# A change to a kernel

A Trainium2 kernel in raw Bass. Each change is traced through the code before it is run; then its result is given, and at the end why.

## The inputs

From the reference program:

~~~python
D_MODEL = 1024
BATCH = 1
SEQ = 1024
DEPTH = 1
GRID_W = 64
CTX_LEN = 256
RET_HEADS = 4
RET_DV = D_MODEL // (2 * RET_HEADS)
RET_DK = RET_DV // 2
HG_HEADS = 4
HG_DV = D_MODEL // (2 * HG_HEADS)
HG_DK = HG_DV
RET_QK_W = RET_HEADS * RET_DK
RET_V_W = RET_HEADS * RET_DV
HG_K_W = HG_HEADS * HG_DK
HG_V_W = HG_HEADS * HG_DV
PROJ_WIDTHS = (RET_QK_W, RET_QK_W, RET_V_W, RET_V_W, HG_K_W, HG_K_W, HG_K_W, HG_V_W, HG_V_W)
PROJ_W = sum(PROJ_WIDTHS)
CHUNK = 64
ROPE_BASE = 10000.0
EPS = 1e-6
N_EXPERTS = 32
TOP_K = 4
D_FF = D_MODEL
SWIGLU_LIMIT = 7.0
SWIGLU_ALPHA = 1.702
MOE_BLOCK = 128
kernel_name = "hybrid_retention_hgrn2_moe_dit"
_drawn_inputs = setup_inputs
def setup_inputs(seed: int = 0) -> dict:
    key = jax.random.key(seed)
    ks = jax.random.split(key, 20)
    f32 = jnp.float32
    sd = D_MODEL ** -0.5
    nrm = lambda k, s: jax.random.normal(k, s, f32)
    return {
        "x": nrm(ks[0], (BATCH, SEQ, D_MODEL)),
        "c": nrm(ks[1], (BATCH, D_MODEL)),
        "ctx": nrm(ks[2], (BATCH, CTX_LEN, D_MODEL)),
        "c_ctx": nrm(ks[3], (D_MODEL,)),
        "w_ada": nrm(ks[4], (DEPTH, D_MODEL, 6 * D_MODEL)) * sd,
        "b_ada": nrm(ks[5], (DEPTH, 6 * D_MODEL)) * 0.02,
        "norm_mix_w": 1.0 + 0.02 * nrm(ks[6], (DEPTH, D_MODEL)),
        "norm_ffn_w": 1.0 + 0.02 * nrm(ks[7], (DEPTH, D_MODEL)),
        "w_in": nrm(ks[8], (DEPTH, D_MODEL, PROJ_W)) * sd,
        "w_out": nrm(ks[9], (DEPTH, D_MODEL, D_MODEL)) * sd,
        "hg_lb": nrm(ks[10], (DEPTH + 1, 2, HG_K_W)) * 0.5,
        "hg_norm_w": 1.0 + 0.02 * nrm(ks[11], (DEPTH, HG_DV)),
        "router_w": nrm(ks[12], (DEPTH, D_MODEL, N_EXPERTS)) * sd,
        "router_b": nrm(ks[13], (DEPTH, N_EXPERTS)) * 0.01,
        "w1": nrm(ks[14], (DEPTH, N_EXPERTS, D_MODEL, 2 * D_FF)) * sd,
        "b1": nrm(ks[15], (DEPTH, N_EXPERTS, 2 * D_FF)) * 0.02,
        "w2": nrm(ks[16], (DEPTH, N_EXPERTS, D_FF, D_MODEL)) * (D_FF ** -0.5),
        "b2": nrm(ks[17], (DEPTH, N_EXPERTS, D_MODEL)) * 0.02,
        "norm_final_w": 1.0 + 0.02 * nrm(ks[18], (D_MODEL,)),
    }
def setup_inputs(seed=0):
    import zlib
    import numpy as np
    out = dict(_drawn_inputs(seed))
    spreads = {}
    factors = {'hg_lb': 2.714,
     'hg_norm_w': 2.982,
     'router_b': 2.855,
     'b1': 6.587,
     'b2': 8.0,
     'norm_final_w': 2.874}
    for name, (base, spread) in spreads.items():
        noise = np.random.default_rng([zlib.crc32(name.encode()), seed]).standard_normal(out[name].shape)
        drawn = base * np.exp(spread * noise) if base else spread * noise
        out[name] = jnp.asarray(drawn.astype(out[name].dtype))
    for name, factor in factors.items():
        out[name] = (out[name] * factor).astype(out[name].dtype)
    return out
~~~

## The kernel

This version passes the check below. Parts that the changes do not touch are left out, as marked.

~~~python
from contextlib import ExitStack
from itertools import accumulate
import math
import numpy as np
import concourse.bass as bass
from concourse import mybir
F32 = mybir.dt.float32
F32R = mybir.dt.float32r
U32 = mybir.dt.uint32
I32 = mybir.dt.int32
ALU = mybir.AluOpType
ACT = mybir.ActivationFunctionType
AX = mybir.AxisListType
P = 128
D = 1024
KT = D // P
CTX, SEQ = 256, 1024
CT, LT = CTX // P, SEQ // P
NT = CT + LT
# ... lines 20 to 24 left out
NE = 32
TOPK = 4
EPS = 1e-6
CAP = 256
LIMIT = 7.0
GLU_MAX = LIMIT / (1.0 + math.exp(-1.702 * LIMIT))
PARTS = SEQ // CAP
UNITS = NE + TOPK * SEQ // CAP
SLOTS = 4
WSLOT = 2048
# ... lines 35 to 40 left out
def constants():
    p = np.arange(P)
    f = np.float32
    out = {"ident": np.eye(P, dtype=f)}
# ... lines 45 to 73 left out
    e, part = np.arange(NE)[:, None], CAP * np.arange(PARTS)[None]
    out["unit_ids"] = np.concatenate([0 * e + np.arange(UNITS)[None], e, 0 * e + part, e * SEQ + part], 1).astype(f)
# ... lines 76 to 78 left out
class Steps:
    def __init__(self, engine, sem, base=0):
        self.engine, self.sem, self.base, self.n = engine, sem, base, 0
    def did(self, ins):
        self.n += 1
        ins.then_inc(self.sem, 1)
        return self.n
    def wait(self, n=None):
        self.engine.wait_ge(self.sem, self.base + (self.n if n is None else n))
    def link(self, ins):
        self.did(ins)
        self.wait()
class Machine:
    def __init__(self, nc, ctx):
        self.nc, self.ctx, self.sem_ctx, self.sems = nc, ctx, ctx, []
    def sb(self, name, shape, dt=F32):
        return self.ctx.enter_context(self.nc.sbuf_tensor(name, shape, dt))
# ... lines 96 to 99 left out
    def ps(self, name, shape=(P, 512), dt=F32):
        return self.ctx.enter_context(self.nc.psum_tensor(name, list(shape), dt))
    def sem(self, name):
        self.sems.append(self.sem_ctx.enter_context(self.nc.semaphore(name)))
        return self.sems[-1]
    def stage(self, keep):
        self.sem_ctx, self.sems, self.stale = ExitStack(), [], keep["stale"].sems
        old = keep["stale"]
        keep["stale"] = self
        self.ctx.callback(old.sem_ctx.close)
        return self
    def clear_stale(self, g):
        for x in self.stale:
            g.sem_clear(x)
def modulate(nc, m, dram, keep):
    with ExitStack() as ctx:
        t = Machine(nc, ctx).stage(keep)
        TURNS = 3
        xt = t.sb("xt", [P, NT, D])
        wa = [t.sb(f"wa{k}", [P, WSLOT]) for k in range(KT)]
        rows = t.sb("rows", [48, P])
        cols = t.sb("cols", [P, 48])
        scs = t.sb("scs", [P, 2, KT])
        square = t.sb("square", [P, D])
        ms = t.sb("ms", [P, NT])
        rstd = t.sb("rstd", [P, NT])
# ... lines 126 to 137 stand in the diff
        eps_set = t.sem("eps_set")
        squared = t.sem("squared")
        root_ready = t.sem("root_ready")
        normed = t.sem("normed")
        turned = t.sem("turned")
        evacuated = t.sem("evacuated")
        cols_turned = t.sem("cols_turned")
        cols_ready = t.sem("cols_ready")
# ... lines 146 to 159 stand in the diff
        @block.sync
        def _(sp):
            sp.dma_start(ident[:], dram["ident"]).then_inc(keep["const_in"], 16)
            sp.dma_start(rows[0:16, :], dram["b_ada"][0, 0:2 * D].rearrange("(r p) -> r p", p=P)).then_inc(c_in, 16)
            sp.dma_start(rows[16:24, :], dram["norm_mix_w"][0].rearrange("(r p) -> r p", p=P)).then_inc(c_in, 16)
            sp.dma_start(rows[24:40, :], dram["hg_lb"].rearrange("a b (r p) -> (a b r) p", p=P)).then_inc(c_in, 16)
            sp.dma_start(sc[:, 0, :], dram["c"][0].rearrange("(p k) -> p k", k=KT)).then_inc(c_in, 16)
            sp.dma_start(sc[:, 1, :], dram["c_ctx"].rearrange("(p k) -> p k", k=KT)).then_inc(c_in, 16)
            w = dram["w_ada"][0].rearrange("(p k) n -> p k n", k=KT)
            def load_x(i):
                src = dram["ctx"][0] if i < CT else dram["x"][0]
                r = i if i < CT else i - CT
                sp.dma_start(xt[:, i, :], src[r * P:(r + 1) * P, :]).then_inc(x_in[i], 16)
            for k in range(KT):
                sp.dma_start(wa[k][:], w[:, k, 0:WSLOT]).then_inc(w_ada_in[k], 16)
                for i in range(2 * k, min(2 * k + 2, NT)):
                    load_x(i)
            for half in range(2):
                load_value_weights(sp, dram, keep, half)
# ... lines 179 to 183 left out
        def _(act):
            def evacuate(i):
                for b in range(2):
                    n = 2 * i + b
                    act.wait_ge(turned, n + 1)
                    act.activation(uT[:, 4 * b:4 * b + 4, i * P:(i + 1) * P], tp[n % TURNS][:].rearrange("p (k t) -> p k t", k=4), ACT.Copy).then_inc(evacuated, 1)
            act.wait_ge(c_in, 80)
            act.activation(scs[:], sc[:], ACT.Sigmoid).then_inc(silu_part, 1)
            act.wait_ge(lb_part, 1)
            act.activation(lb[:], lbd[:], ACT.Sigmoid).then_inc(keep["lb_ready"], 1)
            act.wait_ge(eps_set, 1)
            for i in range(NT):
                act.wait_ge(x_in[i], 16)
                if i:
                    act.wait_ge(squared, i)
                act.activation(square[:], xt[:, i, :], ACT.Square, accum_out=ms[:, i:i + 1]).then_inc(squared, 1)
                act.wait_ge(squared, i + 1)
                act.activation(rstd[:, i:i + 1], ms[:, i:i + 1], ACT.Sqrt, scale=1.0 / D, bias=eps[:]).then_inc(root_ready, 1)
                if i >= 2:
# ... lines 203 to 255 stand in the diff
        def _(pe):
            pe.wait_ge(keep["const_in"], 16)
            pe.wait_ge(c_in, 80)
# ... lines 259 to 266 stand in the diff
                for b in range(2):
                    n = 2 * i + b
                    if n >= TURNS:
                        pe.wait_ge(evacuated, n - TURNS + 1)
# ... lines 271 to 277 stand in the diff
                    mm.then_inc(rows_done, 1)
# ... lines 279 to 294 stand in the diff
    at = h * P + (O_ZF, O_ZB, O_HQ)[i]
    sp.dma_start(keep["h_W"][n % 2], dram["w_in"][0].rearrange("(k p) n -> p k n", p=P)[:, :, at:at + P]).then_inc(keep["h_w_in"][n % 2], 16)
def load_value_weights(sp, dram, keep, half):
    w = dram["w_in"][0].rearrange("(k p) n -> p k n", p=P)[:, half * (KT // 2):(half + 1) * (KT // 2), O_HV:O_HV + 512]
    sp.dma_start(keep["slots"][2 + half][:].rearrange("p (k n) -> p k n", k=KT // 2), w).then_inc(keep["hv_w_in"][half], 16)
def hgrn2(nc, m, dram, keep):
    with ExitStack() as ctx:
        t = Machine(nc, ctx).stage(keep)
        HT = LT // 2
        HALF_TILE = LEVELS[0]
        HN = HT * P
        NL = len(LEVELS)
        DIFF = 8 * (NL - 1)
        NF, FB = len(FINE), 2 * FINE[0]
        KH = KT // 2
        GROUPS, PAIR = 8, 2 * P
        EARLY_FIRST = 2
        FIRST_ROWS = 4
        row_of = lambda x: NT - EARLY + (x + EARLY - 4) % EARLY
        slots, slots_r, uT, ulo, uhi, ident = keep["slots"], keep["slots_r"], keep["uT"], keep["uT_r"], keep["uhi"], keep["ident"]
# ... lines 315 to 325 left out
        assert B_at + 12 * HN + 4 * HT * STEP <= keep["rqk_at"] + 4 * NT * HEADS * P
# ... lines 327 to 329 left out
        ktok0 = t.sb("h_ktok", [P, NT, P])
# ... lines 331 to 349 left out
        val = t.sb("h_val", [P, NT, P])
        total = t.sb("h_total", [P, 2, NT])
# ... lines 352 to 373 left out
        pj = [t.ps(f"h_pj{i}") for i in range(2)]
        ps = [t.ps(f"h_ps{i}") for i in range(4)]
        po = t.ps("h_po")
        tb = [t.ps("h_tb"), po]
        ups = ps + tb
# ... lines 379 to 381 left out
        picked st_ready o_done squared mean_ready root_ready o_ready early_high early_low rows_done rows_taken""".split()
        S = {x: t.sem("h_" + x) for x in names}
# ... lines 384 to 393 left out
        def values_out(e):
            for i in range(4):
                e.wait_ge(v_out[i], 16 * ((NT - i + 3) // 4))
# ... lines 397 to 414 left out
        def ahead_pieces(h):
            return tuple((x[:].rearrange("p (i n) -> p i n", n=STEP), part) for x, part in ((aheadA, slice(0, AN)), (aheadB[h % 2], slice(AN, N))))
# ... lines 417 to 427 left out
        def gate_bank(x):
            return ps[x % 4] if x < LT else pj[x % 2]
# ... lines 430 to 432 left out
        def _(sp):
# ... lines 434 to 470 left out
            sp.dma_start(nw[:], dram["hg_norm_w"].to_broadcast((P, P))).then_inc(S["const_in"], 16)
# ... lines 472 to 474 left out
            for x in range(FIRST_ROWS, NT - 2):
                store_values(x)
            load_gate_weights(0)
            for x in range(NT - 2, NT):
# ... lines 479 to 506 left out
        def _(pe):
            def values(x, which):
                tok = slice(x * P, (x + 1) * P)
                out = ps[x % 4]
# ... lines 511 to 544 left out
            def output_gates(x):
# ... lines 546 to 548 left out
                elif x < 4:
                    pe.wait_ge(S["v_copied"], NT)
# ... lines 551 to 562 left out
            def early_rows(x):
                if x < 2:
                    pe.wait_ge(S["q_ready"], 2 * HEADS - 1 + x)
                else:
                    pe.wait_ge(S["rows_taken"], x - 1)
# ... lines 568 to 576 left out
                mm.then_inc(S["rows_done"], 1)
            def turn_keys(h, n):
# ... lines 579 to 585 left out
                for i in range(min(4, NT - 4 * g)):
                    c = 4 * g + i
                    tt = pe.transpose(tb[n % 2][:, i * P:(i + 1) * P], kdec[d][:, c * P:(c + 1) * P], ident[:])
                tt.then_inc(S["turned"], 1)
            def updates(h):
# ... lines 591 to 594 left out
                for n in range(6):
                    d, g = divmod(n, 3)
                    pe.wait_ge(S["ktok_ready"], 6 * h + n + 1)
                    for i in range(min(4, NT - 4 * g)):
# ... lines 599 to 601 left out
            def scores(h, j):
                half, i = divmod(j, HT)
                out = ps[j % 4]
# ... lines 605 to 640 left out
            def keep_warm(bank, n):
                for _ in range(n):
                    pe.matmul(bank[:, 0:P], ident[:], ident[:], start=True, stop=True)
            keep_warm(ps[3], 14)
# ... lines 645 to 652 left out
            for x in range(FIRST_ROWS, NT - 2):
# ... lines 654 to 656 left out
            for x in range(NT - 2, NT):
# ... lines 658 to 668 left out
            for h in range(HEADS):
# ... lines 670 to 696 left out
                if more:
                    for n in range(6):
                        turn_keys(h + 1, n)
                        if n in (0, 3):
                            keep_warm(ps[0], 10 if n == 0 else 5)
# ... lines 702 to 710 left out
                else:
                    keep_warm(ps[0], 16)
        @block.scalar
        def _(act):
            def high_rows(x):
# ... lines 716 to 718 left out
                act.activation(uhi[:, :, tok], uT[:, :, tok], ACT.Copy).then_inc(S["u_high"], 1)
            def high_values(half):
                act.wait_ge(keep["hv_w_in"][half], 16)
                act.activation(vhi[half][:], slots[2 + half][:], ACT.Copy).then_inc(S["vw_high"], 1)
            def high_chunk(n):
                act.wait_ge(w_in[n % 2], 16 * (n // 2 + 1))
                act.activation(Whi[n % 2], W[n % 2], ACT.Copy).then_inc(S["cw_high"], 1)
            def high_gates(pair):
                act.wait_ge(gw_in[pair], 16)
                act.activation(g_hi[pair][:], g_raw[pair][:], ACT.Copy).then_inc(S["gw_high"], 1)
            def high_early(half):
                act.wait_ge(keep["p_w_in"][half], 16)
                act.wait_ge(S["u_done"], 6 * HEADS)
                act.activation(early_hi[half][:], slots[half][:], ACT.Copy).then_inc(S["early_high"], 1)
            def value(x):
# ... lines 734 to 736 left out
                act.activation(vout[x % 4][:], ps[x % 4][:], ACT.Copy).then_inc(S["v_copied"], 1)
            def output_gate(x):
# ... lines 739 to 741 left out
                act.activation(gout[x % 2][:], gate_bank(x)[:, 0:PAIR], ACT.Copy).then_inc(S["g_copied"], 1)
            def copy_z(h, i):
# ... lines 744 to 751 left out
                act.activation(to, pj[i % 2][:, 0:z - a], ACT.Copy).then_inc(S["z_copied"], 1)
            def logs(h):
# ... lines 754 to 761 left out
                for d in range(2):
                    act.wait_ge(S["z_sig"], 4 * h + 2 * d + 2)
                    for (x, _), (to, _), (ahead, _) in zip(key_pieces(h, d), cum_pieces(h), ahead_pieces(h)):
                        act.activation(ahead[:, :, 1:STEP] if d else to, tiles(x) if d else x, ACT.Ln, scale=bound[:, h, d, 1:2], bias=bound[:, h, d, 0:1]).then_inc(S["logf"], 1)
            def key_decays(h):
                act.wait_ge(S["cumulated"], 6 * h + 3)
                act.wait_ge(S["u_done"], 6 * h)
                for x, part in cum_pieces(h):
                    for i, to in enumerate(range(part.start, part.stop, P)):
                        k = act.activation(kdec[0][:, to:to + P], tiles(x)[:, i], ACT.Exp, scale=-1.0, bias=tiles(x)[:, i, P - 1:P])
# ... lines 772 to 774 left out
                for x, part in ahead_pieces(h):
                    act.activation(tiles(kdec[1][:, part]), x[:, :, 0:P], ACT.Exp).then_inc(S["exped"], 1)
            def query_decays(h):
# ... lines 778 to 780 left out
                for half in range(2):
                    x = ahead_pieces(h)[half][0] if half else ahead_pieces(h)[half][0][:, CT:]
                    for i in range(HT):
                        k = act.activation(tiles(qdec[1])[:, half * HT + i], x[:, i, 0:P], ACT.Exp, scale=-1.0, bias=x[:, i, P:STEP])
                k.then_inc(S["exped"], 1)
            def totals(h):
                for x, part in cum_pieces(h):
                    act.activation(total[:, 0, part.start // P:part.stop // P], tiles(x)[:, :, P - 1], ACT.Exp).then_inc(S["totals"], 1)
                for x, part in ahead_pieces(h):
                    act.activation(total[:, 1, part.start // P:part.stop // P], x[:, :, P], ACT.Exp).then_inc(S["totals"], 1)
            def query_sig(h, j):
# ... lines 792 to 794 left out
                else:
                    act.wait_ge(S["v_done"], NT)
                act.activation(q[:, j * 512:(j + 1) * 512], pj[j][:], ACT.Tanh, scale=0.5).then_inc(S["q_sig"], 1)
            def turned_keys(h, n):
                d, g = divmod(n, 3)
                m_ = min(4, NT - 4 * g)
                act.wait_ge(S["turned"], 6 * h + max(3, n + 1) if d else 6 * h + n + 1)
                act.wait_ge(S["u_done"], 6 * h)
                act.activation(ktok[d][:, 4 * g:4 * g + m_, :], tb[n % 2][:, 0:m_ * P].rearrange("p (i n) -> p i n", i=m_), ACT.Copy).then_inc(S["ktok_ready"], 1)
            def gate_sig(h):
# ... lines 805 to 810 left out
                act.activation(gate_tanh(h), gate_tanh(h), ACT.Copy, scale=0.5, bias=0.5).then_inc(S["g_sig"], 1)
            def early_rows(x):
                act.wait_ge(S["rows_done"], x + 1)
# ... lines 814 to 817 left out
                if row_of(x) < NT - 4:
                    act.wait_ge(S["lev_ready"], 2 * HEADS - 1)
                    act.wait_ge(S["lev_sub"], DIFF * (HEADS - 1) + DIFF // 2)
                act.activation(keep["rqk"][:, row_of(x), :], pj[x % 2][:], ACT.Copy).then_inc(S["rows_taken"], 1)
            def first_level(h, half):
                act.wait_ge(S["s_done"], LT * h + half * HT)
                act.wait_ge(S["middles"], 4 * (h + 1))
                if h == 0 and half == 0:
                    act.wait_ge(S["v_done"], NT)
# ... lines 827 to 830 left out
                for i in range(HT):
                    mf, mb = fwd[:, i, 0, HALF_TILE - 1:HALF_TILE], bwd[:, i, 1, 0:1]
                    act.activation(k4[:, i, 0], fwd[:, i, 0], ACT.Exp, scale=-1.0, bias=mf)
                    k = act.activation(k4[:, i, 1], bwd[:, i, 1], ACT.Exp, bias=middle[:, h % 2, 1, half * HT + i:half * HT + i + 1])
                k.then_inc(S["lev_exp"], 1)
                for i in range(HT):
                    mf, mb = fwd[:, i, 0, HALF_TILE - 1:HALF_TILE], bwd[:, i, 1, 0:1]
                    act.activation(q4[:, i, 0], bwd[:, i, 0], ACT.Exp, scale=-1.0, bias=mb)
                    k = act.activation(q4[:, i, 1], fwd[:, i, 1], ACT.Exp, bias=middle[:, h % 2, 0, half * HT + i:half * HT + i + 1])
# ... lines 840 to 944 left out
        def _(g):
            def levels(h, half, which):
                g.wait_ge(S["s_done"], LT * h + half * HT)
                if h == 0 and half == 0:
                    g.wait_ge(S["v_done"], NT)
                    values_out(g)
                for l in which:
# ... lines 952 to 956 left out
                    mf = fwd[:, :, :, 0, hl - 1:hl].to_broadcast((P, HT, nb, hl))
                    mb = bwd[:, :, :, 1, 0:1].to_broadcast((P, HT, nb, hl))
# ... lines 959 to 961 left out
            def gates(h):
# ... lines 963 to 965 left out
                g.tensor_tensor(gate, gate, nw[:].unsqueeze(1).to_broadcast((P, LT, P)), ALU.mult).then_inc(S["gate_ready"], 1)
# ... lines 967 to 989 left out
        def _(v):
            c = Steps(v, S["dve"])
            def modulated(j):
                a, z = RNG[j]
                b = 1 if j == 0 else 0
                for k in range(KT):
                    v.tensor_scalar(uT[:, k, a:z], uT[:, k, a:z], keep["acol"][:, k, b:b + 1], keep["bcol"][:, k, b:b + 1], ALU.mult, ALU.add).then_inc(keep["u_ready"], 1)
# ... lines 997 to 1040 left out
            def decayed_keys(h, d):
# ... lines 1042 to 1044 left out
                for x, part in key_pieces(h, d):
                    v.tensor_tensor(kdec[d][:, part], kdec[d][:, part], x, ALU.mult).then_inc(S["dec_ready"], 1)
# ... lines 1047 to 1050 left out
            def level(h, half, l):
# ... lines 1052 to 1054 left out
                if l == 0:
                    v.wait_ge(S["s_done"], LT * h + half * HT)
                    if h == 0 and half == 0:
                        v.wait_ge(S["v_done"], NT)
# ... lines 1059 to 1065 left out
            def states(h, d):
# ... lines 1067 to 1072 left out
                U = lambda i: ups[3 * d + i // 4][:, (i % 4) * P:(i % 4 + 1) * P]
                x, a = state[d], total[:, d, :]
                s.link(v.tensor_copy(x[:, LT, :], U(d)))
                first, order = (0, range(LT - 1)) if d == 0 else (LT - 1, range(LT - 1, 0, -1))
                s.link(v.scalar_tensor_tensor(x[:, first, :], x[:, LT, :], a[:, 1 - d:2 - d], U(1 - d), ALU.mult, ALU.add))
                for j in order:
                    to = j + 1 if d == 0 else j - 1
                    s.link(v.scalar_tensor_tensor(x[:, to, :], x[:, j, :], a[:, CT + j:CT + j + 1], U(CT + j), ALU.mult, ALU.add))
                assert s.n == LT + 1
            def pick(h, j):
# ... lines 1083 to 1088 left out
                v.tensor_tensor(st[j % 2][:], ps[j % 4][:, 0:P], far[:], ALU.mult).then_inc(S["picked"], 1)
                v.tensor_tensor(picked[:], ps[j % 4][:, P:P + NF * FB].rearrange("p (r n) -> p r n", r=NF), masks[:], ALU.mult).then_inc(S["picked"], 1)
# ... lines 1091 to 1109 left out
            for x in range(6, NT):
# ... lines 1111 to 1114 left out
            for n, (src, sign) in enumerate([(keep["lb"], 1.0), (keep["oml"], 1.0), (keep["oml"], -1.0)]):
                v.tensor_scalar(bound[:, :, :, n], src[:].rearrange("p (d h) -> p h d", d=2), sign, None, ALU.mult).then_inc(S["bounds"], 1)
# ... lines 1117 to 1183 left out
def project_retention(nc, m, dram, keep):
    with ExitStack() as ctx:
# ... lines 1186 to 1197 left out
        pb = [t.ps(f"p_pb{i}") for i in range(4)]
        prow = t.ps("p_row")
        names = "w_high w_low done taken zeroed row_set ada_added row_summed row_ready row_out b_in trig_in g_sig turned_part turned".split()
        S = {x: t.sem("p_" + x) for x in names}
        w_in = keep["p_w_in"]
        JOBS = [(keep["rqk"], 0, NT - EARLY), (keep["rv"], 0, NT), (keep["rg"], CT, NT)]
        BASE = [0, NT - EARLY, 2 * NT - EARLY, 2 * NT - EARLY + LT]
        sc = keep["silu"]
# ... lines 1206 to 1213 left out
        def _(sp):
            wa = dram["w_ada"][0].rearrange("(p k) n -> p k n", k=KT)
            def load_ada(n):
# ... lines 1217 to 1219 left out
                sp.dma_start(land[n % LANDS], wa[:, k, (2 + c) * D:(3 + c) * D]).then_inc(ada_in[n % LANDS], 16)
# ... lines 1221 to 1243 left out
        def _(pe):
            def keep_warm(n):
                for _ in range(n):
                    pe.matmul(prow[:, 0:P], keep["ident"][:], keep["ident"][:], start=True, stop=True)
            for n, (_, first, end) in enumerate(JOBS):
                for i in range(first, end):
                    x = BASE[n] + i - first
                    if n == 1 and i == 6:
                        pe.wait_ge(S["row_set"], 1)
# ... lines 1253 to 1271 left out
        def _(act):
            def high(n, half):
                i = (2 * n + half) % SLOTS
                act.wait_ge(w_in[i], 16 * ((2 * n + half) // SLOTS + 1))
                act.activation(whi[i][:], slots[i][:], ACT.Copy).then_inc(S["w_high"], 1)
            for n, (to, first, end) in enumerate(JOBS):
                if n == 2:
                    act.wait_ge(S["row_summed"], 1)
                for i in range(first, end):
# ... lines 1281 to 1286 left out
                    if n < 2:
                        act.activation(to[:, i - first, :], pb[x % 4][:], ACT.Copy).then_inc(S["taken"], 1)
# ... lines 1289 to 1291 left out
        def _(v):
# ... lines 1293 to 1296 left out
            def add_ada(n):
# ... lines 1298 to 1300 left out
                if k == 0:
                    v.tensor_scalar(a, land[n % LANDS], sc[:, 0, k:k + 1], None, ALU.mult).then_inc(S["ada_added"], 1)
                else:
                    v.wait_ge(S["ada_added"], n - 3)
                    v.scalar_tensor_tensor(a, land[n % LANDS], sc[:, 0, k:k + 1], a, ALU.mult, ALU.add).then_inc(S["ada_added"], 1)
            v.memset(row_of[:], 0.0).then_inc(S["zeroed"], 1)
            v.wait_ge(S["zeroed"], 1)
            v.memset(row_of[:].rearrange("p j r -> p (j r)")[:, 0:KT * KT:KT + 1], 1.0).then_inc(S["row_set"], 1)
            added = 0
            for i in range(1, NT):
# ... lines 1311 to 1322 left out
            def rotate(i):
# ... lines 1324 to 1328 left out
                cb, sb = (z[:, i, :].unsqueeze(1).to_broadcast((P, 2 * HEADS, HALF)) for z in (cos, sin))
# ... lines 1330 to 1346 left out
def retention(nc, m, dram, keep):
    with ExitStack() as ctx:
        t = Machine(nc, ctx).stage(keep)
        rv, rqk, gate = keep["rv"], keep["rqk"], keep["rg"]
        kd = [t.sb(f"r_kd{i}", [P, NT, P]) for i in range(2)]
# ... lines 1352 to 1361 left out
        tb = [t.ps(f"r_tb{i}") for i in range(2)]
        pu = [t.ps(f"r_pu{i}") for i in range(3)]
        ps = t.ps("r_ps")
        po = [t.ps(f"r_po{i}") for i in range(2)]
        names = """rows_in power_set dve kd_ready qk_turned qT_ready kT_ready qdT_ready
        u_done states_ready s_done st_ready o_done squared mean_ready root_ready o_ready""".split()
        S = {x: t.sem("r_" + x) for x in names}
        o = keep["ret_o"]
        ident = keep["ident"]
        both = lambda h: rqk[:, CT:, h * P:(h + 1) * P]
# ... lines 1372 to 1380 left out
        def _(pe):
            def turn_qk(h):
                for g in range(2):
                    pe.wait_ge(S["qT_ready"], 2 * max(0, h - 1) + (g + 1 if h else 0))
                    pe.wait_ge(S["kT_ready"], 2 * max(0, h - 1) + (g + 1 if h else 0))
                    for i in range(4):
                        tt = pe.transpose(tb[g][:, i * P:(i + 1) * P], rqk[:, CT + 4 * g + i, h * P:(h + 1) * P], ident[:])
                    tt.then_inc(S["qk_turned"], 1)
# ... lines 1389 to 1396 left out
            def scores(h, g):
# ... lines 1398 to 1401 left out
                for i in range(4):
                    mm = pe.matmul(ps[:, i * P:(i + 1) * P], kT[h % 2][:, 4 * g + i, :], qT[h % 2][:, 4 * g + i, :], start=True, stop=True)
# ... lines 1404 to 1415 left out
            def keep_warm(bank, n):
                for _ in range(n):
                    pe.matmul(bank[:, 0:P], ident[:], ident[:], start=True, stop=True)
# ... lines 1419 to 1436 left out
        def _(g):
            def decayed_queries(h, k):
# ... lines 1439 to 1442 left out
                for b in range(2):
                    g.wait_ge(S["qdT_ready"], 4 * h + 2 * k + b)
                    row = rows[:, b, h].unsqueeze(1).to_broadcast((RDK, 4, P))
# ... lines 1446 to 1468 left out
        def _(act):
            def decayed_keys(h):
                if h >= 2:
                    act.wait_ge(S["u_done"], 3 * (h - 1))
                for b in range(2):
                    d = dcol[:, h, 2 + b:3 + b]
                    act.activation(kd[h % 2][:, 0:CT, b * RDK:(b + 1) * RDK], rqk[:, 0:CT, (HEADS + h) * RDK:(HEADS + h + 1) * RDK], ACT.Copy, scale=d)
                    x = act.activation(kd[h % 2][:, CT:, b * RDK:(b + 1) * RDK], both(h)[:, :, RDK:], ACT.Copy, scale=d)
                x.then_inc(S["kd_ready"], 1)
            def turned_qk(h):
                for g in range(2):
# ... lines 1480 to 1483 left out
                    act.activation(qT[h % 2][:, 4 * g:4 * g + 4, :], tb[g][0:RDK, :].rearrange("p (i n) -> p i n", i=4), ACT.Copy).then_inc(S["qT_ready"], 1)
                    act.activation(kT[h % 2][:, 4 * g:4 * g + 4, :], tb[g][RDK:, :].rearrange("p (i n) -> p i n", i=4), ACT.Copy).then_inc(S["kT_ready"], 1)
# ... lines 1486 to 1509 left out
        def _(v):
            c = Steps(v, S["dve"])
            def states(h):
# ... lines 1513 to 1516 left out
                U = lambda b, i: pu[i // 4][b * RDK:(b + 1) * RDK, (i % 4) * P:(i % 4 + 1) * P]
# ... lines 1518 to 1529 left out
            def masked(h, g):
# ... lines 1531 to 1533 left out
                v.tensor_tensor(st[h % 2][:, 4 * g:4 * g + 4, :], ps[:].rearrange("p (i n) -> p i n", i=4), decay[:, h].unsqueeze(1).to_broadcast((P, 4, P)), ALU.mult).then_inc(S["st_ready"], 1)
# ... lines 1535 to 1549 left out
def route(nc, m, dram, keep):
    with ExitStack() as ctx:
# ... lines 1552 to 1558 left out
        earlier = t.sb("o_earlier", [P, P])
# ... lines 1560 to 1571 left out
        part = t.sb("o_part", [P, D])
# ... lines 1573 to 1604 left out
        py = [t.ps(f"o_py{j}", [P, 2, 512]) for j in range(2)]
# ... lines 1606 to 1617 left out
        S = {n: t.sem("o_" + n) for n in names}
# ... lines 1619 to 1621 left out
        ident = keep["ident"]
# ... lines 1623 to 1625 left out
        yo, bias = keep["yo"], keep["bias"]
# ... lines 1627 to 1630 left out
        def _(sp):
# ... lines 1632 to 1635 left out
            for n, dst in enumerate((g1, shift, scale)):
                sp.dma_start(dst[:], dram["ada_rows"][:, n * D:(n + 1) * D].to_broadcast((P, D))).then_inc(S["const_in"], 16)
            sp.dma_start(fw[:], dram["norm_ffn_w"].to_broadcast((P, D))).then_inc(S["const_in"], 16)
# ... lines 1639 to 1641 left out
            sp.dma_start(rb[:], dram["router_b"].to_broadcast((P, NE))).then_inc(S["const_in"], 16)
# ... lines 1643 to 1651 left out
            sp.dma_start(g2rows[:], dram["ada_rows"][:, 3 * D:].to_broadcast((P, D))).then_inc(S["b2_in"], 16)
            sp.wait_ge(S["zeroed"], 1)
# ... lines 1654 to 1681 left out
        def _(pe):
            def turn_merged(i):
# ... lines 1684 to 1687 left out
                for n in range(2):
                    for k in range(4):
                        src = keep["ret_o"][:, k, i, :] if n == 0 else keep["hg_o"][:, i, k * P:(k + 1) * P]
                        tt = pe.transpose(tb[n][:, k * P:(k + 1) * P], src, ident[:])
                    tt.then_inc(S["m_turned"], 1)
# ... lines 1693 to 1727 left out
            def logits(i):
                pe.wait_ge(S["v_ready"], i + 1)
                pe.wait_ge(S["mlo_ready"], 2 * min(LT, i + 3))
                for n in range(2):
                    for k in range(4):
                        tt = pe.transpose(tb[n][:, k * P:(k + 1) * P], vv[i % 2][:, (4 * n + k) * P:(4 * n + k + 1) * P], ident[:])
                    tt.then_inc(S["v_turned"], 1)
# ... lines 1735 to 1753 left out
            def turn_gates(i):
                pe.wait_ge(S["gates_ready"], i + 1)
                pe.wait_ge(S["sum_ready"], min(i, LT - 3))
                pe.transpose(pg(i), gates4[i % 2][:].rearrange("p g e -> p (g e)"), ident[:]).then_inc(S["gates_turned"], 1)
# ... lines 1758 to 1823 left out
            for i in range(4):
                tt = pe.transpose(tb[0][:, i * P:(i + 1) * P], b1rows[:, i, :], ident[:])
            tt.then_inc(S["b1_turned"], 1)
# ... lines 1827 to 1829 left out
        def _(act):
            def high_rows(i):
                for n in range(2):
                    act.wait_ge(S["m_turned"], 2 * i + n + 1)
                    act.activation(mhi[i % 2][:, 4 * n:4 * n + 4, :], tb[n][:].rearrange("p (k n) -> p k n", k=4), ACT.Copy).then_inc(S["mhi_ready"], 1)
            def root(i):
# ... lines 1836 to 1840 left out
                act.activation(ms[i % 2][:], ms[i % 2][:], ACT.Sqrt, scale=1.0 / D, bias=eps[:]).then_inc(S["root_ready"], 1)
# ... lines 1842 to 1844 left out
            def turned_rows(i):
                for n in range(2):
                    act.wait_ge(S["v_turned"], 2 * i + n + 1)
                    act.wait_ge(S["logits_done"], i)
                    act.activation(vT[:, 4 * n:4 * n + 4, :], tb[n][:].rearrange("p (k n) -> p k n", k=4), ACT.Copy).then_inc(S["vT_ready"], 1)
            act.wait_ge(S["set"], 3)
            for j in range(SLOTS):
                act.wait_ge(keep["w_out_in"][j], 16)
                act.activation(whi[j][:], raw[j][:], ACT.Copy).then_inc(S["whi_made"], 1)
                if j == 0:
                    high_rows(0)
            def high_gates(i):
                act.wait_ge(S["gates_turned"], i + 1)
                act.wait_ge(S["shared_done"], 2 * max(0, i - 1))
                act.activation(gT[i % 2][:], pg(i), ACT.Copy).then_inc(S["gates_high"], 1)
            for i in range(LT):
# ... lines 1861 to 1868 left out
                if i == 2:
                    act.wait_ge(S["b2_scaled"], 1)
                    act.activation(b2rows[:], b2raw[:], ACT.Copy).then_inc(S["b2_high"], 1)
                if i == LT - 1:
                    act.activation(warm[:], eps[:], ACT.Sqrt)
                if i == 2:
                    act.wait_ge(S["bias_one"], 1)
                    act.activation(bias[:], yo[:].rearrange("p b n -> p (b n)"), ACT.Copy).then_inc(S["bias_high"], 1)
# ... lines 1877 to 1883 left out
            for x_ in xg:
                act.activation(x_[:].rearrange("p (k n) -> p k n", n=P), ident[:].unsqueeze(1).to_broadcast((P, KT, P)), ACT.Copy, scale=0.0).then_inc(S["xg_set"], 1)
# ... lines 1886 to 1889 left out
            for i in range(RING - 1):
                act.wait_ge(keep["w_in"][i], 16)
                act.activation(whi[i][:], raw[i][:], ACT.Copy).then_inc(S["first_high"], 1)
            act.wait_ge(S["first_high"], RING - 1)
        @block.vector
        def _(v):
# ... lines 1896 to 1901 left out
            def residual(i):
# ... lines 1903 to 1908 left out
                v.tensor_tensor(h[:], part[:], h[:], ALU.add).then_inc(S["h_ready"], 1)
# ... lines 1910 to 1931 left out
            def choose(i):
# ... lines 1933 to 1937 left out
                v.tensor_tensor(ex[:, i, :], top[:, i, 0:TOPK], top[:, i, 0:1].to_broadcast((P, TOPK)), ALU.subtract).then_inc(S["top_ready"], 1)
# ... lines 1939 to 1957 left out
            def gates_by_expert(i):
# ... lines 1959 to 1964 left out
                v.tensor_copy(gates4[i % 2][:], gate_of[:].unsqueeze(1).to_broadcast((P, 4, NE))).then_inc(S["gates_ready"], 1)
# ... lines 1966 to 1985 left out
            v.memset(yo[:], 0.0).then_inc(S["zeroed"], 1)
# ... lines 1987 to 1995 left out
            for i in range(LT):
# ... lines 1997 to 2016 left out
                if i == 2:
# ... lines 2018 to 2022 left out
                    v.tensor_tensor(bias[rows], yo[rows].rearrange("p b n -> p (b n)"), bias[rows].bitcast(F32), ALU.subtract).then_inc(S["bias_ready"], 1)
# ... lines 2024 to 2142 left out
def experts(nc, m, dram, keep):
    with ExitStack() as ctx:
# ... lines 2145 to 2150 left out
        whi, yo, bias = keep["whi"], keep["yo"], keep["bias"]
# ... lines 2152 to 2159 left out
        bcol = t.sb("e_bcol", [P, 2 * KT])
# ... lines 2161 to 2174 left out
        S = {n: t.sem("e_" + n) for n in names}
        total_in = [t.sem(f"e_total_in{i}") for i in range(LT)]
        gath = keep["gath"]
        ident, U, own = keep["ident"], keep["units"], keep["own"]
        assert nc.sbuf_base <= keep["top"]
        FIRST, GROUPS = 2, 8
        ACC_OF = [0, 1, 2, 0]
# ... lines 2182 to 2198 left out
        def _(sp):
            n_units = units_of(sp)
            before_last = sp.snap(sp.value_load(U[0:1, 2 * UNITS + 1:2 * UNITS + 2], min_val=1, max_val=UNITS - 2))
            sp.dma_start(g2[:], dram["ada_rows"][:, 3 * D:].to_broadcast((P, D))).then_inc(S["const_in"], 16)
# ... lines 2203 to 2217 left out
            sp.dma_start(raw[3][:, 0:D], dram["norm_final_w"].rearrange("(a n) -> a n", a=1).to_broadcast((P, D))).then_inc(keep["nw_in"], 16)
# ... lines 2219 to 2308 left out
        def _(pe):
            n_units = units_of(pe)
            def turn(src, at, bank):
                for k in range(4):
                    tt = pe.transpose(tb[bank][:, k * P:(k + 1) * P], src[:, (4 * at + k) * P:(4 * at + k + 1) * P], ident[:])
# ... lines 2314 to 2422 left out
        def _(act):
            act.sem_inc(S["whi_made"], RING - 1)
            n_units = units_of(act)
            def high(i, u):
                act.wait_ge(w_in[i % PIECES], (u + i // PIECES) * 16 + 16)
                act.wait_ge(S["piece_done"], u * PIECES + max(0, i - RING + 1))
                act.activation(whi[i % RING][:], raw[i % PIECES][:], ACT.Copy).then_inc(S["whi_made"], 1)
            def high_part(to, k4, b, g, count, step):
                act.wait_ge(S["turned"], count)
                act.activation(to[:, 4 * k4:4 * k4 + 4, b * P:(b + 1) * P], tb[g % 2][:].rearrange("p (k n) -> p k n", k=4), ACT.Copy).then_inc(S["hi_made"], step)
            for r in range(FIRST):
                high_part(xhi, r, 0, r, r + 1, 1)
            with act.Fori(0, n_units) as u:
                cnt = count_of(act, u)
                base = u * GROUPS + FIRST
                def body(nb):
                    def part(to, k4, b, g):
                        high_part(to, k4, b, g, base + TURNED[nb][g], STEP[nb][g])
                    def act_part(hf):
# ... lines 2442 to 2444 left out
                        else:
                            act.wait_ge(S["act_ready"], u * 2 + (hf + 1))
                            act.activation(ahi[:, 4 * hf:4 * hf + 4, :], by_column(lin), ACT.Copy).then_inc(S["hi_made"], STEP[nb][g])
                    def swished(hf):
                        act.wait_ge(S["act_ready"], u * 2 + hf)
                        if nb == 2:
                            act.wait_ge(S["glu_ready"], u * 2 + (hf + 1))
                            src = glu
                        else:
                            act.wait_ge(S["piece_done"], u * PIECES + (4 * hf + 2))
                            src = acc[ACC_OF[2 * hf]]
                        act.activation(swish[:, 0:nb], src[:, 0:nb], ACT.Gelu_apprx_sigmoid).then_inc(S["swish_made"], 1)
                    act.wait_ge(S["a_passed"], u)
                    act.activation(spark[:], ident[0:1, 0:1], ACT.Gelu_apprx_sigmoid).then_inc(S["a_passed"], 1)
# ... lines 2459 to 2490 left out
        def _(v):
# ... lines 2492 to 2502 left out
            def pick(u):
                v.tensor_copy(pick1[0:2 * NE], own[0:2 * NE, bass.ds(u, 1)].to_broadcast((2 * NE, P))).then_inc(S["pick_ready"], 1)
                v.tensor_copy(bcol[:], keep["b1T"][:, :, bass.ds(expert_of(v, u), 1)].rearrange("p c e -> p (c e)")).then_inc(S["bcol_ready"], 1)
# ... lines 2506 to 2513 left out
            with v.Fori(0, n_units) as u:
# ... lines 2515 to 2521 left out
                def body(nb):
                    def part(to, hi, k4, b, g):
# ... lines 2524 to 2617 left out
def build(nc, dram, stages=99):
    with ExitStack() as ctx:
# ... lines 2620 to 2628 left out
        keep = dict(
# ... lines 2630 to 2633 left out
            ident=m.sb("ident", [P, P]), const_in=m.sem("const_in"),
# ... lines 2635 to 2676 left out
~~~

## The check

Each version is built for the chip and then run in the instruction-level simulator with its race detector on. The run must end, and the outputs must be finite and agree with the reference within bounds. A version can fail by a data race, a semaphore race, a deadlock, NaN or inf, wrong values, a read of memory that it has not written, or a refusal by the build. The simulator fills memory that was never written with NaN and refuses most reads of bytes that still belong to an earlier tile.

## Change 1, to the kernel above

~~~diff
--- before.py
+++ after.py
@@ -126,12 +126,12 @@
         eps = t.sb("eps", [P, 1])
         acol, bcol = keep["acol"], keep["bcol"]
         lbd = t.sb("lbd", [P, 8])
-        adar = t.sb("adar", [2, 4, 512])
-        part = t.sb("part", [P, 2, 512])
-        of_row = t.sb("of_row", [P, 2, 2])
+        QUAD = P // 4
+        adar = t.sb("adar", [P, 512])
+        both = t.sb("both", [P, KT, QUAD])
         tp = [t.ps(f"tp{i}") for i in range(TURNS)]
         pa = t.ps("pa")
-        pr = [t.ps(f"pr{i}") for i in range(4)]
+        pr = t.ps("pr")
         x_in = [t.sem(f"x_in{i}") for i in range(NT)]
         w_ada_in = [t.sem(f"w_ada_in{k}") for k in range(KT)]
         c_in = t.sem("c_in")
@@ -146,14 +146,12 @@
         silu_part = t.sem("silu_part")
         s_ready = t.sem("s_ready")
         rows_done = t.sem("rows_done")
-        rows_taken = t.sem("rows_taken")
         rows_copied = t.sem("rows_copied")
         ada_cols = t.sem("ada_cols")
         dve = t.sem("mod_dve")
         lb_part = t.sem("lb_part")
         zeroed = t.sem("mod_zeroed")
-        row_set = t.sem("mod_row_set")
-        part_added = t.sem("mod_part_added")
+        both_set = t.sem("both_set")
         uT, lb, oml, sc = keep["uT"], keep["lb"], keep["oml"], keep["silu"]
         ident = keep["ident"]
         block = ctx.enter_context(nc.Block())
@@ -203,53 +201,39 @@
                     evacuate(i - 2)
             evacuate(NT - 2)
             evacuate(NT - 1)
-            for j in (2, 3):
-                act.wait_ge(rows_done, 1 + j // 3)
-                act.activation(adar[:, j, :], pr[j][0:2, :], ACT.Copy).then_inc(rows_copied, 1)
+            act.wait_ge(rows_done, 1)
+            act.activation(adar[:, 256:], pr[:, 256:], ACT.Copy).then_inc(rows_copied, 1)
         @block.vector
         def _(v):
             c = Steps(v, dve)
             v.memset(eps[:], EPS).then_inc(eps_set, 1)
+            v.memset(both[:], 0.0).then_inc(zeroed, 1)
             v.wait_ge(silu_part, 1)
             v.tensor_tensor(sc[:], sc[:], scs[:], ALU.mult).then_inc(s_ready, 1)
+            v.wait_ge(zeroed, 1)
+            v.wait_ge(s_ready, 1)
+            v.tensor_copy(both[:, :, 0:2], sc[:].rearrange("p b k -> p k b")).then_inc(both_set, 1)
             v.wait_ge(cols_turned, 1)
             v.tensor_copy(cols[:, 0:40], pa[:, 64:104]).then_inc(cols_ready, 1)
             v.wait_ge(cols_ready, 1)
             v.tensor_tensor(lbd[:], cols[:, 24:32], cols[:, 32:40], ALU.subtract).then_inc(lb_part, 1)
             v.wait_ge(keep["lb_ready"], 1)
             v.tensor_scalar(oml[:], lb[:], -1.0, 1.0, ALU.mult, ALU.add).then_inc(keep["lb_ready"], 1)
-            v.memset(of_row[:], 0.0).then_inc(zeroed, 1)
-            v.wait_ge(zeroed, 1)
-            v.memset(of_row[:].rearrange("p b r -> p (b r)")[:, 0:4:3], 1.0).then_inc(row_set, 1)
             def norm(i):
                 r = rstd[:, i:i + 1]
                 v.wait_ge(root_ready, i + 1)
                 c.link(v.reciprocal(r, r))
                 v.tensor_scalar(xt[:, i, :], xt[:, i, :], r, None, ALU.mult).then_inc(normed, 1)
-            def add_part(k):
-                v.wait_ge(w_ada_in[k], 16)
-                if k:
-                    v.wait_ge(part_added, 2 * k)
-                for b in range(2):
-                    src = wa[k][:, 3 * 512:]
-                    if k == 0:
-                        v.tensor_scalar(part[:, b, :], src, sc[:, b, k:k + 1], None, ALU.mult).then_inc(part_added, 1)
-                    else:
-                        v.scalar_tensor_tensor(part[:, b, :], src, sc[:, b, k:k + 1], part[:, b, :], ALU.mult, ALU.add).then_inc(part_added, 1)
-            v.wait_ge(s_ready, 1)
-            for k in range(KT):
-                for i in range(2 * k - 2, min(2 * k, NT)):
-                    if i >= 0:
-                        norm(i)
-                add_part(k)
+            for i in range(NT):
+                norm(i)
             v.wait_ge(rows_done, 1)
-            for j in range(2):
-                v.tensor_copy(adar[:, j, :], pr[j][0:2, :]).then_inc(rows_taken, 1)
+            v.tensor_copy(adar[:, 0:256], pr[:, 0:256]).then_inc(rows_copied, 1)
             v.wait_ge(ada_cols, 1)
-            pv = pa[:, 0:32].rearrange("p (j b) -> p j b", b=2)
-            bias = cols[:, 0:16]
-            c.did(v.tensor_tensor(bcol[:], pv[:, 0:8, :], bias[:, 0:8].unsqueeze(2).to_broadcast((P, 8, 2)), ALU.add))
-            c.link(v.tensor_tensor(acol[:], pv[:, 8:16, :], bias[:, 8:16].unsqueeze(2).to_broadcast((P, 8, 2)), ALU.add))
+            pv = pa[:].rearrange("p (s j r) -> p j s r", s=4, j=4)[:, :, :, 0:2]
+            bias = cols[:, 0:16].rearrange("p (j s) -> p j s", s=4)
+            by_part = lambda x: x[:].rearrange("p (j s) b -> p j s b", s=4)
+            c.did(v.tensor_tensor(by_part(bcol), pv[:, 0:2], bias[:, 0:2].unsqueeze(3).to_broadcast((P, 2, 4, 2)), ALU.add))
+            c.link(v.tensor_tensor(by_part(acol), pv[:, 2:4], bias[:, 2:4].unsqueeze(3).to_broadcast((P, 2, 4, 2)), ALU.add))
             c.link(v.scalar_tensor_tensor(acol[:], acol[:], 1.0, cols[:, 16:24].unsqueeze(2).to_broadcast((P, 8, 2)), ALU.add, ALU.mult))
             c.wait()
         @block.tensor
@@ -259,8 +243,8 @@
             pe.transpose(pa[:, 64:104], rows[0:40, :], ident[0:40, 0:40]).then_inc(cols_turned, 1)
             def ada_products(k):
                 pe.wait_ge(w_ada_in[k], 16)
-                for j in range(3):
-                    mm = pe.matmul(pr[j][0:2, :], sc[:, :, k], wa[k][:, j * 512:(j + 1) * 512], start=(k == 0), stop=(k == KT - 1))
+                for j in range(4):
+                    mm = pe.matmul(pr[j * QUAD:(j + 1) * QUAD, :], both[:, k, :], wa[k][:, j * 512:(j + 1) * 512], start=(k == 0), stop=(k == KT - 1))
                 return mm
             def turn(i):
                 pe.wait_ge(normed, i + 1)
@@ -271,7 +255,7 @@
                     for k in range(4):
                         tt = pe.transpose(tp[n % TURNS][:, k * P:(k + 1) * P], xt[:, i, (4 * b + k) * P:(4 * b + k + 1) * P], ident[:])
                     tt.then_inc(turned, 1)
-            pe.wait_ge(s_ready, 1)
+            pe.wait_ge(both_set, 1)
             for k in range(KT):
                 mm = ada_products(k)
                 if k == KT - 1:
@@ -279,16 +263,10 @@
                 for i in range(2 * k - 2, min(2 * k, NT)):
                     if i >= 0:
                         turn(i)
-            pe.wait_ge(row_set, 1)
-            pe.wait_ge(part_added, 2 * KT)
-            for b in range(2):
-                mm = pe.matmul(pr[3][0:2, :], of_row[:, b, :], part[:, b, :], start=(b == 0), stop=(b == 1))
-            mm.then_inc(rows_done, 1)
             pe.wait_ge(cols_ready, 1)
-            pe.wait_ge(rows_taken, 2)
             pe.wait_ge(rows_copied, 2)
-            for j in range(16):
-                tt = pe.transpose(pa[:, 2 * j:2 * j + 2], adar[0:2, j // 4, j % 4 * P:(j % 4 + 1) * P], ident[0:2, 0:2])
+            for n in range(4):
+                tt = pe.transpose(pa[:, n * P:(n + 1) * P], adar[:, n * P:(n + 1) * P], ident[:])
             tt.then_inc(ada_cols, 1)
 def load_recurrence_weights(sp, dram, keep, n):
     h, i = divmod(n, 3)
~~~

### Trace

1. The hunks, in order.
 - Allocations: `adar` becomes [128, 512]; `part` and `of_row` go; `both` [128, 8, 32] is new; `pr` shrinks from four banks to one.
 - Semaphores: `rows_taken`, `row_set` and `part_added` go; `both_set` is new.
 - Scalar: one copy of `pr[:, 256:]`, after `rows_done` ≥ 1.
 - Vector: `both` is zeroed and filled, `add_part` goes, the norms run plainly, `pr[:, 0:256]` is copied, and `pa` is viewed anew.
 - Tensor products: four matmuls per k, into partitions 32j to 32j+31 of `pr`.
 - Tensor start: the wait is on `both_set` in place of `s_ready`.
 - Tensor tail: the `of_row` matmuls go, and four full transposes replace sixteen small ones.

2. Space. `adar` takes 2 KiB per partition where it took 8, `both` takes 1 KiB, and `part` gave back 4 KiB. PSUM use is three `tp`, `pa` and `pr`, five banks of eight. Both memories shrink.

3. Who writes `both` before PE reads it? `v.memset(both[:], 0.0)` raises `zeroed` to 1. The vector queue waits for `zeroed` 1 and `s_ready` 1, then `v.tensor_copy(both[:, :, 0:2], sc[:].rearrange("p b k -> p k b"))` writes [128, 8, 2] and raises `both_set`. PE waits `both_set` ≥ 1. All 32 columns are defined: two carry data and thirty are zero. The same-engine write-after-write and read-after-write both have waits.

4. Matmul geometry. For k = 0, 3 and 7 the stationary operand is `both[:, k, :]`, 128 by 32, and the moving operand is `wa[k][:, j*512:(j+1)*512]`, 128 by 512. The output is 32 partitions by 512 fp32, one bank. Starts are 0, 32, 64 and 96, all allowed column tiles under the Trainium skill's TensorE page. Can `start=(k == 0)` of j = 1 erase j = 0? The PSUM page gives the clear as bank by written quadrant, and each j owns one quadrant, so four open groups in one bank are independent. Column tiles may share a bank; all these matmuls use the same full row span.

5. Does `rows_done` cover all four groups? The function returns the last `mm`, j = 3. At k = 7 the line inside `if k == KT - 1:` is printed as `mm.then_inc(rows_done, 1)`. Matmuls complete in program order, so value 1 means all 32 matmuls are done. The removed `of_row` tail took the second increment with it, and the scalar queue now waits for 1 only. No wait for 2 remains in the printed lines.

6. Can the queues wait on each other for ever? The vector queue raises `both_set` needing only `silu_part`. PE transposes `rows` before waiting for `both_set`, giving `cols_turned`; the vector queue answers with `cols_ready` and `lb_part`, which the scalar queue needs before its row loop. `norm(0)` waits `root_ready` 1, `norm(5)` waits 6, `norm(9)` waits 10. PE at k = 1 turns tiles 0 and 1, at k = 5 turns 8 and 9, and at k = 6 and 7 turns none. `evacuate(0)` runs in the scalar loop at i = 2 and frees the `tp` bank needed by later turns. The DMA queue shows no waits in its weight and x loads. Each edge points back to work already issuable.

7. Removed waits. The vector queue no longer waits for `w_ada_in[k]`, but it no longer reads `wa` either. PE still has `pe.wait_ge(w_ada_in[k], 16)`. `rows_taken` is replaced by a second increment of `rows_copied`; two engines add one each and PE waits for 2, so neither increment alone can meet it.

8. Layout of the result. Row 32s + b of `adar` holds ada column 512s + f for input b. Transpose n puts it at `pa[p, 128n + 32s + b]`, with f = 128n + p, so the tile index is 4s + n. The view `"p (s j r) -> p j s r"` names the transpose index s and the quadrant j. `pv[:, 0:2]` therefore lists tiles 4j + s for 0 to 7, and `bias` split as `(j s)` lists the same. `bcol` gets shift tiles 0 to 7, `acol` gets 8 to 15. Shapes agree at [128, 2, 4, 2], three free dimensions, and only one input is PSUM.

9. Overwrite of `pa`. The transposes cover columns 0 to 511, including 64 to 103 holding the earlier turned rows. PE waits `cols_ready` ≥ 1 first, so that copy is finished. Unused rows 2 to 31 of each quadrant are zero products of finite weights, so they add no NaN.

10. The two readers of `pr`. Scalar: `act.wait_ge(rows_done, 1)`, then `act.activation(adar[:, 256:], pr[:, 256:], ACT.Copy)`. Vector: `v.wait_ge(rows_done, 1)`, then `v.tensor_copy(adar[:, 0:256], pr[:, 0:256])`. Byte ranges are disjoint in both `pr` and `adar`, so no bytes race. Is the bank shared? `pr` is one 2 KiB bank, and both reads span all four quadrants. The old code read `pr[0]` and `pr[1]` on one engine and `pr[2]` and `pr[3]` on the other, different banks.

11. Does anything order those two reads? Scalar reaches its wait after `evacuate(NT - 1)`, vector after `norm(9)`. The last turn precedes the products of k = 6 and 7 on PE, so both queues are likely parked when the last matmul raises `rows_done`, and both start together. `rows_copied` is waited on by PE only. No increment by one reader is waited on by the other before its read. The PSUM page says ScalarE reading while VectorE reads one bank and quadrant raises the collision error, at disjoint columns too.

12. Weighing. Allocation, grouping, layout and queue progress close. What remains is the shared bank, read by two engines released by one increment with no order between them. A check treating only write conflicts as races would let it through, since both are reads. By the hardware rule the pair is an unordered bank conflict, so the forecast is a data race at the split copy of `pr`, with real uncertainty over whether read against read is reported.

Verdict before the run: it fails with a data race (chance of passing: 42 in 100).

### Result

The version failed with a data race.

~~~text
PsumBankConflict: PSUM bank conflict (core 0): Activation READ(pr) and the earlier DVE READ(pr) both use PSUM bank 4, partitions 0-31, and nothing orders them: the earlier instruction is DVE instruction #28 and engine Activation is only synchronized with DVE instructions through #27.
Prior Instruction I-241 : DVE TensorCopy wait:S[rows_done]>=1 out=[dt.float32@adar_set:[[512, 128], [1, 256]]] in=[dt.float32@pr_set:[[512, 128], [1, 256]]]  update:S[rows_copied]++1
Current Instruction I-184 : ACT Activation wait:S[rows_done]>=1 out=[dt.float32@adar_set+256:[[512, 128], [1, 256]]] in=[dt.float32@pr_set+256:[[512, 128], [1, 256]], 0, 1, 0] func=ActivationFunctionType.Copy  update:S[rows_copied]++1
~~~

## Trying a fix

Step 11 found this: no edge orders the two readers of `pr`. The message names the Activation read and DVE instruction #28 on bank 4, while Activation is synchronized only through #27. This repair orders them; `rows_copied` already marks the vector copy's end.

~~~diff
--- before.py
+++ after.py
@@ -203,4 +203,5 @@
             evacuate(NT - 1)
             act.wait_ge(rows_done, 1)
+            act.wait_ge(rows_copied, 1)
             act.activation(adar[:, 256:], pr[:, 256:], ACT.Copy).then_inc(rows_copied, 1)
         @block.vector
~~~

The scalar copy now starts only after the vector copy of `pr` has completed, so bank 4 has one reader at a time. The vector copy needs `rows_done` alone, so no cycle arises. The scalar increment follows its own wait, and PE still needs both increments to reach 2. The remaining risk is a second fault in the four-quadrant products or the new view of `pa`, whose layout steps 4 and 8 traced. Chance of passing: 88 in 100.

The patched version passed the check.

The run confirms that ordering the two reads of `pr` clears the conflict and that the rest of the change passes in the simulator; the patched version was not run on a chip. The patch cures the fault. It gives up any overlap of the two copies, which the bank forbids anyway, and keeps the split copy, the quadrants and both `rows_copied` increments. The reverse order was not tried.

## Why change 1 failed

The deciding rule comes from the PSUM page of the Trainium skill: two engines on one bank and quadrant must be ordered, even for two reads at disjoint columns. Before the change the split was safe because the vector queue read `pr[0]` and `pr[1]` and the scalar queue `pr[2]` and `pr[3]`, which are separate banks. A run on a chip would go wrong when the reads overlap: that page reports `PSUM_COLLISION` and wrong data.

The trace in hindsight. The forecast was right, and step 11 decided it on the ground laid in step 10.

Step 11's "likely parked" is a guess about timing, but the finding does not need it; the missing order suffices. The result settles step 12's doubt "over whether read against read is reported": it is.

The patched version keeps the quadrant layout and the `pa` view, so in the simulator it also bears out steps 4 and 8. The new wait for 1 on the same semaphore is safe: the scalar queue's own increment is ordered after that wait, so the vector copy alone can meet it.

To carry over. When a change merges several PSUM tensors into one bank, check whether accesses that two engines made to separate banks, reads or writes, now share a bank and a quadrant with nothing ordering them; disjoint columns and read-only access do not make that safe.
